# A change to a kernel

A Trainium2 kernel in Tile for eight cores. Each change is traced through the code before it is run; then its result is given, and at the end why.

## The inputs

From the reference program:

~~~python
D_MODEL = 2048
BATCH = 1
SEQ = 512
DEPTH = 1
GRID_W = 64
ROPE_THETA = 10000.0
Q_BLOCK = 128
EPS = 1e-6
HEAD_DIM = 128
HA = 8
HKV = 2
G_A = HA // HKV
HB = 8
QK_NOPE = 128
QK_ROPE = 64
V_DIM = 128
KV_RANK = 512
QK_B = QK_NOPE + QK_ROPE
W_QA = HA * HEAD_DIM
W_KA = HKV * HEAD_DIM
W_VA = HKV * HEAD_DIM
W_QB = HB * QK_B
W_CKV = KV_RANK
W_KPE = QK_ROPE
W_IN = W_QA + W_KA + W_VA + W_QB + W_CKV + W_KPE
MIX_A = HA * HEAD_DIM
MIX_B = HB * V_DIM
MIX_W = MIX_A + MIX_B
D_FF = 4 * D_MODEL
N_MOD = 6
kernel_name = "hybrid_gqa_mla_axialrope_block"
_drawn_inputs = setup_float32
def setup_float32(seed: int = 0) -> dict:
    key = jax.random.key(0)
    ks = jax.random.split(key, 20)
    f = jnp.float32
    def w(k, shape, fan_in):
        return jax.random.normal(k, shape, f) * (fan_in ** -0.5)
    def gain(k, shape):
        return 1.0 + 0.05 * jax.random.normal(k, shape, f)
    L = DEPTH
    return {
        "x": jax.random.normal(ks[0], (BATCH, SEQ, D_MODEL), f),
        "c": jax.random.normal(ks[1], (BATCH, D_MODEL), f),
        "w_ada": w(ks[2], (L, D_MODEL, N_MOD * D_MODEL), D_MODEL),
        "b_ada": 0.02 * jax.random.normal(ks[3], (L, N_MOD * D_MODEL), f),
        "g_pre_attn": gain(ks[4], (L, D_MODEL)),
        "w_in": w(ks[5], (L, D_MODEL, W_IN), D_MODEL),
        "g_q_a": gain(ks[6], (L, HEAD_DIM)),
        "g_k_a": gain(ks[7], (L, HEAD_DIM)),
        "g_ckv": gain(ks[8], (L, KV_RANK)),
        "w_kv_b": w(ks[9], (L, KV_RANK, HB * (QK_NOPE + V_DIM)), KV_RANK),
        "g_out_a": gain(ks[10], (L, MIX_A)),
        "g_out_b": gain(ks[11], (L, MIX_B)),
        "w_out": w(ks[12], (L, MIX_W, D_MODEL), MIX_W),
        "g_post_attn": gain(ks[13], (L, D_MODEL)),
        "g_pre_mlp": gain(ks[14], (L, D_MODEL)),
        "w_mlp_in": w(ks[15], (L, D_MODEL, D_FF), D_MODEL),
        "w_mlp_out": w(ks[16], (L, D_FF, D_MODEL), D_FF),
        "g_post_mlp": gain(ks[17], (L, D_MODEL)),
    }
def setup_float32(seed=0):
    import zlib
    import numpy as np
    out = dict(_drawn_inputs(seed))
    spreads = {}
    factors = {'g_pre_attn': 7.518,
     'g_q_a': 8.0,
     'g_k_a': 8.0,
     'g_ckv': 3.505,
     'g_out_a': 3.224,
     'g_out_b': 3.352}
    for name, (base, spread) in spreads.items():
        noise = np.random.default_rng([zlib.crc32(name.encode()), seed]).standard_normal(out[name].shape)
        drawn = base * np.exp(spread * noise) if base else spread * noise
        out[name] = __import__('jax').numpy.asarray(drawn.astype(out[name].dtype))
    for name, factor in factors.items():
        out[name] = (out[name] * factor).astype(out[name].dtype)
    return out
def setup_inputs():
    return {k: jnp.asarray(v).astype(jnp.bfloat16) for k, v in setup_float32(0).items()}
~~~

## The kernel

This version passes the check below.

~~~python
import numpy as np
import ml_dtypes
import concourse.bass as bass
from concourse import mybir
BF = mybir.dt.bfloat16
F32 = mybir.dt.float32
ALU = mybir.AluOpType
ACT = mybir.ActivationFunctionType
AX = mybir.AxisListType
RG = [list(range(8))]
ALL = ("core_a", "core_b", "hbm")
EPS = 1e-6
def input_shard_spec():
    return {
        "w_kv_b": (None, None, ALL),
        "w_mlp_in": (None, None, ALL),
        "w_mlp_out": (None, ALL, None),
    }
def _rope_np(dim):
    t = np.arange(512)
    row, col = (t // 64).astype(np.float32), (t % 64).astype(np.float32)
    half = dim // 2
    inv = np.float32(10000.0) ** (-np.arange(0, half, 2, dtype=np.float32) / np.float32(half))
    ar, ac = row[:, None] * inv, col[:, None] * inv
    ang = np.concatenate([ar, ar, ac, ac], axis=-1).astype(np.float32)
    def lay(a):
        d = a.shape[1] // 2
        a = a.reshape(4, 16, 8, 2 * d).transpose(0, 2, 1, 3).reshape(4, 128, 2 * d)
        return np.concatenate([a[:, :, 0:d // 2].transpose(1, 0, 2).reshape(128, -1), a[0, :, d:d + d // 2]], 1)
    return lay(np.cos(ang)).astype(np.float32), lay(np.sin(ang)).astype(np.float32)
def kernel(tc, ins, outs):
    nc = tc.nc
    V, S, G, T = nc.vector, nc.scalar, nc.gpsimd, nc.tensor
    out = outs[0]
    def gate(later, *earlier, sync=True):
        kind = mybir.DependencyClass.Sync if sync else mybir.DependencyClass.NoSync
        for e in earlier:
            tc.add_manual_dep(later.ins, e.ins.name, mybir.DependencyInfo(kind, mybir.DependencyReason.DATA), reason="pace")
    p = np.arange(128)
    ident = np.eye(128, dtype=np.float32)
    selY = np.zeros((128, 2, 32), np.float32)
    for t in range(2):
        for i in range(16):
            selY[np.arange(8) * 16 + i, t, t * 16 + i] = 1
    selX = np.zeros((8, 128, 2, 32), np.float32)
    for k in range(8):
        for t in range(2):
            for i in range(16):
                selX[k, 16 * k + i, t, 16 * t + i] = 1
    cb = np.concatenate([ident, selY.reshape(128, -1)], 1).astype(ml_dtypes.bfloat16)
    hh = ((p[:, None] % 16 == p[None, :] % 16) & (p[:, None] // 64 == p[None, :] // 64)).astype(np.float32)
    cosA, sinA = _rope_np(128)
    cosB, sinB = _rope_np(64)
    cf = np.concatenate([np.full((128, 1), 1 / 16, np.float32), hh], 1).astype(np.float32)
    ctab = np.concatenate([cosA, sinA, cosB, sinB], 1).astype(np.float32)
    d_cb = nc.inline_tensor(cb, name="c_bf")
    d_cf = nc.inline_tensor(cf, name="c_f32")
    d_tab = nc.inline_tensor(ctab, name="c_tab")
    d_sx = nc.inline_tensor(selX.reshape(1024, 64).astype(ml_dtypes.bfloat16), name="c_selx")
    pid = nc.sync.partition_id()
    pidg = nc.gpsimd.partition_id()
    import contextlib
    es = contextlib.ExitStack()
    with es:
        sb = es.enter_context(tc.sbuf_pool(name="sb", bufs=1))
        ovp = es.enter_context(tc.sbuf_pool(name="ov", bufs=1))
        psp = es.enter_context(tc.psum_pool(name="ps", bufs=1))
        K = 1024
        def ov(shape, dt, name, kb):
            return ovp.tile(shape, dt, name=name, tag=name, offset=int(kb * K))
        def st(shape, dt=BF, name=None, tag=None, bufs=1):
            return sb.tile(shape, dt, name=name, tag=tag or name, bufs=bufs)
        def ps(name, shape, dt=F32, tag="acc"):
            return psp.tile(shape, dt, name=name, tag=tag, bufs={"acc": 4, "tp": 2, "sm": 2}[tag])
        def xchg(pairs, stream, **kw):
            with tc.collective(replica_groups=RG, shared_outs=[o[:] for o, _ in pairs], sems=len(pairs), stream=stream) as cc:
                incs = [cc.remote_dma_broadcast_einops(o[:], i, remote_sem=s, **kw) for (o, i), s in zip(pairs, cc.sems)]
                trig = list(cc.triggers)
                for (o, _), s, n in zip(pairs, cc.sems, incs):
                    cc.wait_inc(s, n, acquire=[o[:]])
            return trig
        nc.scalar.preload_act_table_set("natural_log_exp_and_others")
        ET = mybir.EngineType
        es.enter_context(tc.manual_schedule(engines={ET.PE, ET.Activation, ET.DVE, ET.Pool}))
        DS = nc.sync.dma_start
        ct = st([128, 16], BF, "ct")
        DS(out=ct[:], in_=ins["c"][0, :].rearrange("(p j) -> p j", j=16))
        consb = st([128, 192], BF, "consb")
        DS(out=consb[:], in_=d_cb[:, :])
        x = ov([128, 4, 2048], BF, "x", 0)
        xin = ins["x"][0].rearrange("(t i s) d -> t s i d", i=16, s=8)
        DS(out=x[:, 0, :], in_=xin[0])
        consf = st([128, 129], F32, "consf")
        wa = ins["w_ada"][0].rearrange("(p j) n -> p j n", j=16)
        ada1 = [ov([128, 4, 512], BF, f"ada1_{k}", 64 + 4 * k) for k in range(4)]
        bsl = st([128, 6], BF, "bsl")
        ba = ins["b_ada"][0]
        for k in range(4):
            DS(out=ada1[k][:, :, 0:256], in_=wa[:, 4 * k:4 * k + 4, bass.ds(pid * 256, 256)])
            DS(out=ada1[k][:, :, 256:512], in_=wa[:, 4 * k:4 * k + 4, bass.ds(pid * 256 + 2048, 256)])
            if k == 0:
                DS(out=consf[:, 0:1], in_=d_cf[:, 0:1])
                DS(out=bsl[:, 0:2], in_=ba[bass.ds(pid * 256, 256)].rearrange("(j p) -> p j", p=128))
                DS(out=bsl[:, 2:4], in_=ba[bass.ds(pid * 256 + 2048, 256)].rearrange("(j p) -> p j", p=128))
                DS(out=bsl[:, 4:6], in_=ins["g_pre_attn"][0, bass.ds(pid * 256, 256)].rearrange("(j p) -> p j", p=128))
        for t in range(1, 4):
            DS(out=x[:, t, :], in_=xin[t])
        eps = st([128, 1], F32, "eps")
        V.memset(eps[:], EPS)
        ones = st([128, 128], BF, "ones")
        V.memset(ones[:], 1.0)
        identb = consb[:, 0:128]
        selYb = consb[:, 128:192].rearrange("p (t m) -> p t m", t=2)
        hhf = consf[:, 1:129]
        s16 = consf[:, 0:1]
        def rstd(o, ss, n, w):
            tmp = st([128, w], F32, "rstdtmp%d" % w, bufs=2)
            S.activation(tmp[:], ss, ACT.Ln, bias=eps[:, 0:1], scale=1.0 / n)
            S.activation(o, tmp[:], ACT.Exp, scale=-0.5)
        ca = st([128, 16], F32, "ca")
        ce = st([128, 16], F32, "ce")
        V.tensor_scalar(ce[:], ct[:], -1.0, 80.0, ALU.mult, ALU.min)
        S.activation(ce[:], ce[:], ACT.Exp)
        V.tensor_scalar(ce[:], ce[:], 1.0, None, ALU.add)
        V.reciprocal(ce[:], ce[:])
        V.tensor_tensor(ca[:], ce[:], ct[:], ALU.mult)
        chi = st([128, 16], BF, "chi")
        clo = st([128, 16], BF, "clo")
        V.tensor_copy(chi[:], ca[:])
        V.tensor_tensor(clo[:], ca[:], chi[:], ALU.subtract)
        chl = st([128, 16, 2], BF, "chl")
        V.tensor_copy(chl[:, :, 0], chi[:])
        V.tensor_copy(chl[:, :, 1], clo[:])
        crep = st([128, 16, 32], BF, "crep")
        V.tensor_copy(crep[:, :, 0:16], chi[:].unsqueeze(2).broadcast_to([128, 16, 16]))
        V.tensor_copy(crep[:, :, 16:32], clo[:].unsqueeze(2).broadcast_to([128, 16, 16]))
        def matvec(tiles, name):
            acc = ps("mv_" + name, [128, 512], tag="sm")
            for k in range(4):
                for q in range(4):
                    T.matmul(acc[32 * q:32 * q + 32, :], lhsT=crep[:, 4 * k + q, :], rhs=tiles[k][:, q, :],
                             start=(k == 0), stop=(k == 3))
            rows = ov([128, 512], F32, "mvrows" + name, {"b0": 147, "b1": 155.25}[name])
            V.tensor_copy(rows[:], acc[:])
            return rows
        n_ev = [0]
        def evac(o, i, scale=None, e=None):
            n_ev[0] += 1
            if e == "S" or (e is None and n_ev[0] % 2):
                if scale is None:
                    return S.copy(o, i)
                return S.activation(o, i, ACT.Copy, scale=scale)
            if scale is None:
                return V.tensor_copy(o, i)
            return V.tensor_scalar(o, i, scale, None, ALU.mult)
        xT = ov([128, 16, 512], BF, "xT", 16)
        ssx = st([128, 4], F32, "ssx")
        rx = st([128, 4], F32, "rx")
        junkx = ov([128, 2048], BF, "junkx", 32)
        junk = st([128, 512], BF, "junk")
        def xsq(t):
            S.activation(junkx[:], x[:, t, :], ACT.Square, accum_out=ssx[:, t:t + 1])
        def xtr(t, gs, e):
            for g in gs:
                tp = ps("xtp", [128, 4, 128], BF, tag="acc")
                for c in range(4):
                    T.transpose(tp[:, c, :], x[:, t, (4 * g + c) * 128:(4 * g + c + 1) * 128], identb)
                evac(xT[:, 4 * g:4 * g + 4, 128 * t:128 * t + 128], tp[:], e=e[g % len(e)])
        xsq(0)
        xtr(0, range(4), "V")
        mps = ps("mps", [128, 4, 2], tag="sm")
        for k in range(4):
            for q in range(4):
                for b in range(4):
                    mpsw = T.matmul(mps[:, b, :], lhsT=ada1[k][:, q, 128 * b:128 * b + 128], rhs=chl[:, 4 * k + q, :],
                                    start=(k + q + b == 0), stop=(k + q + b == 9))
        modp = st([128, 4], F32, "modp")
        V.tensor_tensor(modp[:], mps[:, :, 0], bsl[:, 0:4], ALU.add)
        V.tensor_tensor(modp[:], modp[:], mps[:, :, 1], ALU.add)
        modw = V.scalar_tensor_tensor(modp[:, 2:4], modp[:, 2:4], 1.0, bsl[:, 4:6], ALU.add, ALU.mult)
        modall = st([128, 8, 4], F32, "modall")
        xchg([(modall, modp[:])], None, repeat="R p f -> S p R f")
        for t in range(1, 4):
            xtr(t, range(4), "V")
            xsq(t)
        shbf = st([128, 16], BF, "shbf")
        V.tensor_copy(shbf[:].rearrange("p (r j) -> p r j", j=2), modall[:, :, 0:2])
        shrep = [shbf[:, c:c + 1].broadcast_to([128, 128]) for c in range(16)]
        W = ov([128, 16, 520], BF, "W", 96)
        wi = ins["w_in"][0].rearrange("(c p) n -> p c n", p=128)
        for k in range(2):
            cs = slice(8 * k, 8 * k + 8)
            for d in (DS(out=W[:, cs, 0:64], in_=wi[:, cs, bass.ds(pid * 64 + 1024, 64)]),
                      DS(out=W[:, cs, 64:128], in_=wi[:, cs, bass.ds(pid * 64 + 3072, 64)]),
                      DS(out=W[:, cs, 128:136], in_=wi[:, cs, bass.ds(pid * 8 + 3584, 8)])):
                gate(d, mpsw)
        gqk = st([128, 2, 128], BF, "gqk")
        DS(out=gqk[:, 0, :], in_=ins["g_q_a"][0, :].partition_broadcast(128))
        DS(out=gqk[:, 1, :], in_=ins["g_k_a"][0, :].partition_broadcast(128))
        selX_ = st([128, 2, 32], BF, "selX")
        DS(out=selX_[:].rearrange("p a b -> p (a b)"), in_=d_sx[bass.ds(pid * 128, 128), :])
        tab = ov([128, 480], F32, "tab", 112.5)
        DS(out=tab[:], in_=d_tab[:, :])
        DS(out=W[:, :, 136:264], in_=wi[:, :, bass.ds(pid * 128, 128)])
        DS(out=W[:, :, 264:520], in_=wi[:, :, bass.ds(pid * 192 + 1536, 256)])
        gcol = st([128, 2], BF, "gcol")
        DS(out=gcol[:, 0:1], in_=ins["g_out_a"][0, bass.ds(pid * 128, 128)].unsqueeze(1))
        DS(out=gcol[:, 1:2], in_=ins["g_out_b"][0, bass.ds(pid * 128, 128)].unsqueeze(1))
        gckv = st([128, 4], BF, "gckv")
        DS(out=gckv[:], in_=ins["g_ckv"][0].rearrange("(j p) -> p j", p=128))
        gcolf = st([128, 2], F32, "gcolf")
        gckvf = st([128, 4], F32, "gckvf")
        for c in range(16):
            evac(xT[:, c, :], xT[:, c, :], modall[:, c // 2, 2 + c % 2:3 + c % 2], e="V")
        rstd(rx[:], ssx[:], 2048, 4)
        gtab = [ov([128, 4, 128], F32, f"gtab{k}", 118.5 + 2 * k) for k in range(4)]
        def expand(E, o, k, d, g):
            f = d // 4
            k0 = k * 160 if d == 128 else 320 + k * 80
            row = tab[:, k0:k0 + 4 * f].rearrange("p (t f) -> p t f", f=f)
            col = tab[:, k0 + 4 * f:k0 + 5 * f].unsqueeze(1).broadcast_to([128, 4, f])
            for h, src in enumerate((row, col)):
                for w in range(2):
                    e = 2 * h + w
                    dst = o[:, :, f * e:f * e + f]
                    if g is None:
                        last = E.tensor_copy(dst, src)
                    else:
                        last = E.tensor_tensor(dst, src, g[:, f * e:f * e + f].unsqueeze(1).broadcast_to([128, 4, f]), ALU.mult)
            return last
        tB = [st([128, 4, 64], F32, f"tB{k}") for k in range(2)]
        t_cB, t_sB = tB[0][:], tB[1][:]
        psS = [ps(f"psS{t}", [128, 136]) for t in range(4)]
        bps = ps("bps", [128, 136], tag="sm")
        for c in range(16):
            T.matmul(bps[:], lhsT=shrep[c], rhs=W[:, c, 0:136], start=(c == 0), stop=(c == 15))
            for t in range(4):
                T.matmul(psS[t][:], lhsT=xT[:, c, 128 * t:128 * t + 128], rhs=W[:, c, 0:136], start=(c == 0), stop=(c == 15))
        bias = st([128, 456], F32, "bias")
        S.copy(bias[:, 0:136], bps[:])
        kvs = st([128, 4, 136], BF, "kvs")
        for t in range(4):
            kvw = V.scalar_tensor_tensor(kvs[:, t, :], psS[t][:], rx[:, t:t + 1], bias[:, 0:136], ALU.mult, ALU.add)
        kvg = ov([128, 8, 4, 136], BF, "kvg", 134.5)
        for m in range(2):
            expand(G, tB[m], m, 64, None)
        gtw = []
        for k in range(2):
            for m in range(2):
                gtw.append(expand(V, gtab[2 * k + m], m, 128, gqk[:, k, :]))
        kvtrig = xchg([(kvg, kvs[:])], None, repeat="R p t f -> S p R t f")
        def proj(c0, c1, nm, tag):
            bp = ps("b" + nm, [128, c1 - c0], tag="sm")
            for c in range(16):
                T.matmul(bp[:], lhsT=shrep[c], rhs=W[:, c, c0:c1], start=(c == 0), stop=(c == 15))
            S.copy(bias[:, c0:c1], bp[:])
            def run(t):
                acc = ps("p" + nm, [128, c1 - c0], tag=tag)
                for c in range(16):
                    T.matmul(acc[:], lhsT=xT[:, c, 128 * t:128 * t + 128], rhs=W[:, c, c0:c1], start=(c == 0), stop=(c == 15))
                return acc
            return run
        big = []
        def bulk(first=None, lag=3, **kw):
            d = DS(**kw)
            if first is not None:
                gate(d, first)
            if len(big) >= lag:
                gate(d, big[-lag])
            big.append(d)
            return d
        wkv = st([128, 4, 256], BF, "wkv")
        bulk(first=gtw[1], out=wkv[:], in_=ins["w_kv_b"][0].rearrange("(c p) n -> p c n", p=128))
        wo = ov([128, 2, 2048], BF, "wo", 126.5)
        for h in range(2):
            bulk(first=gtw[1], out=wo[:, h, :], in_=ins["w_out"][0, bass.ds(pid * 128 + 1024 * h, 128), :])
        bcol = st([128, 4, 2], BF, "bcol")
        gcol3 = st([128, 3, 2], BF, "gcol3")
        for k in range(2):
            DS(out=bcol[:, :, k], in_=ba.rearrange("(m d) -> m d", m=6)[2:6, bass.ds(pid * 256 + 128 * k, 128)].rearrange("m p -> p m"))
        for k, nm in enumerate(("g_post_attn", "g_pre_mlp", "g_post_mlp")):
            DS(out=gcol3[:, k, :], in_=ins[nm][0, bass.ds(pid * 256, 256)].rearrange("(j p) -> p j", p=128))
        DS(out=consf[:, 1:129], in_=d_cf[:, 1:129])
        ada2 = []
        for gcp in range(2):
            tiles = [ov([128, 4, 512], BF, f"ada2_{gcp}_{k}", 64 + 16 * gcp + 4 * k) for k in range(4)]
            for k in range(4):
                for mm in range(2):
                    off = 2048 * (2 + 2 * gcp + mm)
                    bulk(out=tiles[k][:, :, 256 * mm:256 * mm + 256], in_=wa[:, 4 * k:4 * k + 4, bass.ds(pid * 256 + off, 256)])
            ada2.append(tiles)
        W1 = [ov([128, 16, 256], BF, f"W1_{k}", 32 + 8 * k) for k in range(4)]
        w1in = ins["w_mlp_in"][0].rearrange("(c p) n -> p c n", p=128)
        def w1load(zw):
            for c in range(16):
                bulk(first={1: zw[0], 2: zw[0], 3: zw[4], 4: zw[5], 5: zw[5], 6: zw[5], 12: hsw[0], 13: hsw[0], 14: hsw[0]}.get(c), out=W1[c // 4][:, 4 * (c % 4):4 * (c % 4) + 4, :], in_=w1in[:, 4 * (c % 4):4 * (c % 4) + 4, 256 * (c // 4):256 * (c // 4) + 256])
        def rope(o, src, ctab_, stab_, D, E, ts, rs=None):
            n = len(ts)
            sl = slice(ts[0], ts[-1] + 1)
            a = st([128, 4, D], F32, "ropeA%d" % D, bufs=1)
            b = st([128, 4, D], F32, "ropeB%d" % D, bufs=1)
            if rs is None:
                E.tensor_tensor(a[:, 0:n], src[:, sl], ctab_[:, sl], ALU.mult)
                E.tensor_tensor(b[:, 0:n], src[:, sl], stab_[:, sl], ALU.mult)
            else:
                for t in ts:
                    E.scalar_tensor_tensor(a[:, t, :], src[:, t, :], rs[:, t:t + 1], ctab_[:, t, :], ALU.mult, ALU.mult)
                    E.scalar_tensor_tensor(b[:, t, :], src[:, t, :], rs[:, t:t + 1], stab_[:, t, :], ALU.mult, ALU.mult)
            f = D // 4
            av = a[:, 0:n].rearrange("p t (h w f) -> p (t h) w f", w=2, f=f)
            bv = b[:, 0:n].rearrange("p t (h w f) -> p (t h) w f", w=2, f=f)
            oview = o[:, sl].rearrange("p t (h w f) -> p (t h) w f", w=2, f=f)
            E.tensor_tensor(oview[:, :, 0, :], av[:, :, 0, :], bv[:, :, 1, :], ALU.subtract)
            E.tensor_tensor(oview[:, :, 1, :], av[:, :, 1, :], bv[:, :, 0, :], ALU.add)
        def tpose4(dst, src, D, e, ts=(0, 1, 2, 3)):
            tp = ps("tp4", [128, 512], BF, tag="tp")
            a, b = 128 * ts[0], 128 * ts[-1] + 128
            for t in ts:
                T.transpose(tp[0:D, 128 * t:128 * t + 128], src(t), identb)
            evac(dst[:, a:b], tp[0:D, a:b], e=e)
        qaf = ov([128, 4, 128], F32, "qaf", 144)
        qproja = proj(136, 264, "qa", "acc")
        ssq = st([128, 4], F32, "ssq")
        rq = st([128, 4], F32, "rq")
        scA = st([128, 4], F32, "scA")
        nscA = st([128, 4], F32, "nscA")
        qar = st([128, 4, 128], BF, "qar")
        def qap(t):
            acc = qproja(t)
            V.scalar_tensor_tensor(qaf[:, t, :], acc[:], rx[:, t:t + 1], bias[:, 136:264], ALU.mult, ALU.add)
            S.activation(junk[:, 0:128], qaf[:, t, :], ACT.Square, accum_out=ssq[:, t:t + 1])
        def qan(ts):
            sl = slice(ts[0], ts[-1] + 1)
            rstd(rq[:, sl], ssq[:, sl], 128, 2)
            S.activation(scA[:, sl], rq[:, sl], ACT.Copy, scale=128 ** -0.5)
            S.activation(nscA[:, sl], rq[:, sl], ACT.Copy, scale=-(128 ** -0.5))
            rope(qar, qaf, gtab[0], gtab[1], 128, V, ts)
        qap(0)
        qap(1)
        qan((0, 1))
        xown = st([128, 2, 512], BF, "xown")
        def xownf(hf, e):
            gp = ps("xo", [128, 512], tag="sm")
            for b in range(2):
                for t in range(2):
                    for a in range(2):
                        g, q = 2 * t + a, 2 * a + b
                        T.matmul(gp[32 * g:32 * g + 32, :], lhsT=selX_[:, b, :], rhs=x[:, 2 * hf + t, 512 * q:512 * q + 512], start=(b == 0), stop=(b == 1))
            evac(xown[:, hf, :], gp[:], e=e)
        qn = st([128, 4, 128], BF, "qn")
        qpf = ov([128, 4, 64], F32, "qpf", 146)
        qprojb = proj(264, 456, "qb", "acc")
        def qbp(t):
            acc = qprojb(t)
            V.scalar_tensor_tensor(qn[:, t, :], acc[:, 0:128], rx[:, t:t + 1], bias[:, 264:392], ALU.mult, ALU.add)
            V.scalar_tensor_tensor(qpf[:, t, :], acc[:, 128:192], rx[:, t:t + 1], bias[:, 392:456], ALU.mult, ALU.add)
        qbp(0)
        qpr = st([128, 4, 64], BF, "qpr")
        ckT = ov([128, 4, 512], BF, "ckT", 151)
        def ckt(c, e):
            tp = ps("tpc", [128, 512], BF, tag="acc")
            for t in range(4):
                for o in range(2):
                    T.transpose(tp[64 * o:64 * o + 64, 128 * t:128 * t + 128], kvg[:, 2 * c + o, t, 64:128], identb)
            evac(ckT[:, c, :], tp[:], gckvf[:, c:c + 1], e=e)
        ssc = st([128, 4], F32, "ssc")
        rc = st([128, 4], F32, "rc")
        def sscf(t):
            S.activation(junk[:, 0:512].rearrange("p (r c) -> p r c", r=8), kvg[:, :, t, 64:128], ACT.Square, accum_out=ssc[:, t:t + 1])
        grp = (pidg // 4) * 2
        kaf = ov([128, 4, 128], F32, "kaf", 149)
        va = st([128, 4, 128], BF, "va")
        kpf = st([128, 4, 64], F32, "kpf")
        G.tensor_copy(kaf[:].rearrange("p t (r c) -> p r t c", r=2), kvg[:, bass.ds(grp, 2), :, 0:64])
        G.tensor_copy(kpf[:].rearrange("p t (r c) -> p r t c", r=8), kvg[:, :, :, 128:136])
        G.tensor_copy(va[:].rearrange("p t (r c) -> p r t c", r=2), kvg[:, bass.ds(grp + 4, 2), :, 0:64])
        G.tensor_copy(gckvf[:], gckv[:])
        kpr = st([128, 4, 64], BF, "kpr")
        rope(kpr, kpf, t_cB, t_sB, 64, G, (0, 1, 2, 3))
        ssk = st([128, 4], F32, "ssk")
        rk = st([128, 4], F32, "rk")
        for t in range(4):
            S.activation(junk[:, 0:128], kaf[:, t, :], ACT.Square, accum_out=ssk[:, t:t + 1])
        rstd(rk[:], ssk[:], 128, 4)
        kar = st([128, 4, 128], BF, "kar")
        ckt(0, "V")
        ckt(1, "V")
        ckt(2, "S")
        ckt(3, "S")
        rope(kar, kaf, gtab[2], gtab[3], 128, V, (0, 1, 2, 3), rk)
        qaT = st([128, 512], BF, "qaT")
        kaT = st([128, 512], BF, "kaT")
        tpose4(qaT[:], lambda t: qar[:, t, :], 128, "V", (0, 1))
        qbp(1)
        rope(qpr, qpf, t_cB, t_sB, 64, G, (0, 1))
        for t in range(4):
            sscf(t)
        tpose4(kaT[:], lambda t: kar[:, t, :], 128, "V")
        rstd(rc[:], ssc[:], 512, 4)
        G.tensor_copy(gcolf[:], gcol[:])
        kvb = st([128, 4, 256], BF, "kvb")
        def kvmm(t, e):
            acc = ps("kvps", [128, 256], tag=("sm", "tp")[t % 2])
            for c in range(4):
                T.matmul(acc[:], lhsT=ckT[:, c, 128 * t:128 * t + 128], rhs=wkv[:, c, :], start=(c == 0), stop=(c == 3))
            evac(kvb[:, t, :], acc[:], rc[:, t:t + 1], e=e)
        kpT = st([64, 512], BF, "kpT")
        knT = st([128, 512], BF, "knT")
        qnT = st([128, 512], BF, "qnT")
        qpT = st([64, 512], BF, "qpT")
        grows = ov([128, 4, 512], BF, "grows", 122.5)
        msend = st([128, 4, 2], F32, "msend")
        msb = st([128, 4, 2], BF, "msb")
        mgb = st([128, 8, 4, 2], BF, "mgb")
        def gates_col(gcp, rows):
            mp = ps("mp", [128, 4], tag="tp")
            for k in range(4):
                T.matmul(mp[:, k:k + 1], lhsT=rows[:, 128 * k:128 * k + 128], rhs=s16, start=True, stop=True)
            V.tensor_tensor(msend[:, 2 * gcp:2 * gcp + 2, :].rearrange("p a b -> p (a b)"), mp[:], bcol[:, 2 * gcp:2 * gcp + 2, :].rearrange("p a b -> p (a b)"), ALU.add)
        def gates_send():
            V.tensor_copy(msb[:, 1, :], msend[:, 1, :])
            V.tensor_tensor(msb[:, 0, :], msend[:, 0, :], gcol3[:, 0, :], ALU.mult)
            V.scalar_tensor_tensor(msb[:, 2, :], msend[:, 2, :], 1.0, gcol3[:, 1, :], ALU.add, ALU.mult)
            zw.append(V.tensor_tensor(msb[:, 3, :], msend[:, 3, :], gcol3[:, 2, :], ALU.mult))
            xchg([(mgb, msb[:])], None, repeat="R p a b -> S p R a b")
        def gates_bc(m, e):
            gp = ps("gp", [128, 512])
            for j in range(4):
                for b in (1, 0):
                    for g in range(4):
                        n = 16 + 16 * b
                        T.matmul(gp[32 * g:32 * g + n, 128 * j:128 * j + 128], lhsT=mgb[:, 4 * (g % 2) + 2 * b + j // 2, m, j % 2:j % 2 + 1].broadcast_to([128, n]),
                                 rhs=identb, start=True, stop=True)
            evac(grows[:, m, :], gp[:], e=e)
        scB = 192 ** -0.5
        rls = st([128, 2, 4], F32, "rls")
        Ps, PTs, oTs, zrs = {}, {}, {}, {}
        def score(u):
            h, t = u // 4, u % 4
            qs = slice(128 * t, 128 * t + 128)
            s_ps = ps("s_ps", [128, 512])
            if h == 0:
                T.matmul(s_ps[:], lhsT=qaT[:, qs], rhs=kaT[:], start=True, stop=True)
            else:
                T.matmul(s_ps[:], lhsT=qnT[:, qs], rhs=knT[:], start=True, stop=False)
                T.matmul(s_ps[:], lhsT=qpT[:, qs], rhs=kpT[:], start=False, stop=True)
            mx = st([128, 1], F32, "mx", bufs=4)
            V.reduce_max(mx[:], s_ps[:], axis=AX.X)
            nm = st([128, 1], F32, "nm", bufs=4)
            V.tensor_scalar(nm[:], mx[:], nscA[:, t:t + 1] if h == 0 else -scB, None, ALU.mult)
            P = st([128, 512], BF, "P", bufs=4)
            ls = st([128, 1], F32, "ls", bufs=8)
            S.activation(P[:], s_ps[:], ACT.Exp, bias=nm[:, 0:1], scale=scA[:, t:t + 1] if h == 0 else scB, accum_out=ls[:, 0:1])
            Ps[u] = (P, ls)
        def trans(u, e):
            h, t = u // 4, u % 4
            P, ls = Ps[u]
            if t % 2 == 0:
                PTs[u // 2] = st([128, 4, 256], BF, "PT", bufs=2)
            tp = ps("tpp", [128, 4, 128], BF, tag="tp")
            for c in range(4):
                T.transpose(tp[:, c, :], P[:, 128 * c:128 * c + 128], identb)
            evac(PTs[u // 2][:, :, 128 * (t % 2):128 * (t % 2) + 128], tp[:], e=e)
            V.reciprocal(rls[:, h, t:t + 1], ls[:])
        def pv(g):
            h = g // 2
            o_ps = ps("o_ps", [128, 256], tag="sm")
            for c in range(4):
                T.matmul(o_ps[:], lhsT=va[:, c, :] if h == 0 else kvb[:, c, 128:256], rhs=PTs[g][:, c, :], start=(c == 0), stop=(c == 3))
            oT = st([128, 256], BF, "oT", bufs=3)
            sq = st([128, 256], BF, "sq", bufs=3)
            V.tensor_scalar(oT[:], o_ps[:], gcolf[:, h:h + 1], None, ALU.mult)
            S.activation(sq[:], o_ps[:], ACT.Square)
            zs = [ov([128, 2050], BF, f"zs{g}{tt}", (134.5, 134.5, 48, 100.25)[g] + 4.03125 * tt) for tt in range(2)]
            oTs[g] = (oT, sq, zs)
        def zproj(g, tt, tag="acc"):
            h = g // 2
            oT, sq, zs = oTs[g]
            t = 2 * (g % 2) + tt
            r = rls[:, h, t:t + 1]
            sp = ps("ssp", [128, 1], tag="tp")
            T.matmul(sp[:], lhsT=sq[:, 128 * tt:128 * tt + 128], rhs=ones[:, 0:1], start=True, stop=True)
            V.tensor_scalar(zs[tt][:, 2048:2049], sp[:], r, r, ALU.mult, ALU.mult)
            V.tensor_copy(zs[tt][:, 2049:2050], ones[:, 0:1])
            for n in range(4):
                acc = ps("zacc", [128, 512], tag=tag)
                T.matmul(acc[:], lhsT=oT[:, 128 * tt:128 * tt + 128], rhs=wo[:, h, 512 * n:512 * n + 512], start=True, stop=True)
                last = evac(zs[tt][:, 512 * n:512 * n + 512], acc[:], r)
            zw.append(last)
        zw, ztrig = [], []
        ZR = [[64, 68.0625, 72.125, 151], [79.9375, 83.96875, 112.5, 116.53125]]
        def zsend(hf):
            pairs = []
            for h in range(2):
                zs = oTs[2 * h + hf][2]
                zr = [ov([128, 2050], BF, f"zr{h}{hf}{tt}", ZR[hf][2 * h + tt]) for tt in range(2)]
                pairs += [(zr[tt], zs[tt][:]) for tt in range(2)]
                zrs[2 * h + hf] = zr
            ztrig.extend(xchg(pairs, "z", rearrange="R (S i) c -> S (R i) c"))
        def row_ss(src):
            ss = st([128, 1], F32, "rr", bufs=2)
            S.activation(junk[:], src, ACT.Square, accum_out=ss[:])
            return ss
        def row_sum(ss):
            hp = ps("hp", [128, 1], tag="tp")
            T.matmul(hp[:], lhsT=hhf, rhs=ss[:], start=True, stop=True)
            return hp
        def rstdb(o, ss, b):
            tmp = st([128, 1], F32, "rstdtmp1", bufs=2)
            S.activation(tmp[:], ss, ACT.Ln, bias=b[:, 0:1], scale=1.0 / 2048)
            S.activation(o, tmp[:], ACT.Exp, scale=-0.5)
        x1s, h2g, hsw = {}, {}, []
        htrig = []
        def post(hf):
            ssz = ps("ssz", [128, 2], tag="tp")
            psz = []
            for h in range(2):
                zr = zrs[2 * h + hf]
                pz = ps(f"pz{h}", [128, 512], tag="sm")
                def pzmm(tt):
                    for b in range(2):
                        for a in range(2):
                            g, q = 2 * tt + a, 2 * a + b
                            T.matmul(pz[32 * g:32 * g + 32, :], lhsT=selYb[:, b, :], rhs=zr[tt][:, 512 * q:512 * q + 512], start=(b == 0), stop=(b == 1))
                pzmm(0)
                for tt in range(2):
                    for b in range(2):
                        for g in (2 * tt, 2 * tt + 1):
                            T.matmul(ssz[32 * g:32 * g + 32, h:h + 1], lhsT=selYb[:, b, :], rhs=zr[tt][:, 2048:2049], start=(b == 0), stop=(b == 1))
                pzmm(1)
                psz.append(pz)
            za = ov([128, 512], F32, f"za{hf}", (149, 108.375)[hf])
            S.copy(za[:], psz[0][:])
            lab = st([128, 2], F32, "lab", bufs=2)
            S.activation(lab[:], ssz[:], ACT.Ln, bias=eps[:, 0:1], scale=1.0 / 1024)
            ebias = st([128, 1], F32, "ebias", bufs=2)
            V.tensor_scalar(ebias[:], ssz[:, 1:2], EPS / 1024, EPS * EPS, ALU.mult, ALU.add)
            rat = st([128, 1], F32, "rat", bufs=2)
            V.tensor_tensor(rat[:], lab[:, 1:2], lab[:, 0:1], ALU.subtract)
            S.activation(rat[:], rat[:], ACT.Exp, scale=0.5)
            zt = ov([128, 512], F32, f"zt{hf}", 155)
            zl = V.scalar_tensor_tensor(zt[:], za[:], rat[:, 0:1], psz[1][:], ALU.mult, ALU.add)
            zw.append(zl)
            yield
            rz = st([128, 1], F32, "rz", bufs=2)
            ss = row_ss(zt[:])
            V.tensor_tensor(zt[:], zt[:], grows[:, 0, :], ALU.mult)
            yield
            hp = row_sum(ss)
            rstdb(rz[:], hp[:], ebias)
            x1 = ov([128, 512], F32, f"x1_{hf}", 151 + 2 * hf)
            V.scalar_tensor_tensor(x1[:], zt[:], rz[:, 0:1], xown[:, hf, :], ALU.mult, ALU.add)
            x1s[hf] = x1
            r2 = st([128, 1], F32, "r2", bufs=2)
            ss = row_ss(x1[:])
            V.tensor_tensor(zt[:], x1[:], grows[:, 2, :], ALU.mult)
            yield
            hp = row_sum(ss)
            rstdb(r2[:], hp[:], eps)
            h2 = st([128, 512], BF, "h2", bufs=1)
            V.scalar_tensor_tensor(h2[:], zt[:], r2[:, 0:1], grows[:, 1, :], ALU.mult, ALU.add)
            yield
            tp = ps("h2tp", [128, 4, 128], BF, tag="tp")
            for j in range(4):
                T.transpose(tp[:, j, :], h2[:, 128 * j:128 * j + 128], identb)
            hs = st([128, 4, 128], BF, "h2s", bufs=2)
            for t in range(2):
                hl = V.tensor_copy(hs[:].rearrange("p j (q t i) -> p j q t i", q=4, t=2)[:, :, :, t, :], tp[:, :, 64 * t:64 * t + 64].rearrange("p j (q i) -> p j q i", q=4))
            hsw.append(hl)
            hg = ov([128, 8, 4, 128], BF, f"h2g{hf}", (88, 134.5)[hf])
            htrig.extend(xchg([(hg, hs[:])], "h", repeat="R p j f -> S p R j f"))
            h2g[hf] = hg
        uT = ov([128, 8, 512], BF, "uT", 142.5625)
        def mlp1(hf, m):
            acc = ps("uacc", [128, 256])
            for q in range(4):
                for j in range(4):
                    kc = 4 * q + j
                    T.matmul(acc[:].rearrange("p (r f) -> p r f", r=8), lhsT=W1[m // 2][:, kc, 128 * (m % 2):128 * (m % 2) + 128],
                             rhs=h2g[hf][:, :, j, 32 * q:32 * q + 32], start=(kc == 0), stop=(kc == 15))
            ur = st([128, 256], BF, "ur", bufs=2)
            S.activation(ur[:].rearrange("p (t r i) -> p r t i", t=2, r=8), acc[:].rearrange("p (r t i) -> p r t i", r=8, t=2), ACT.Relu)
            V.tensor_tensor(uT[:, m, 256 * hf:256 * hf + 256], ur[:], ur[:], ALU.mult)
        yrs, ypss = {}, {}
        yst, ylast = {}, [None]
        def ysend(tt):
            xchg([(yrs[1, n, tt], yst[1, n, tt][:]) for n in range(4)], "y", rearrange="R (S i) c -> S (R i) c")
        def mlp2(hf, n, tt, mid=None):
            if hf == 0:
                if tt == 0:
                    yst[hf, n] = ov([128, 2, 512], BF, f"ys{hf}{n}", 64 + 2 * n)
                dst = yst[hf, n][:, tt, :]
            else:
                yst[hf, n, tt] = ov([128, 512], BF, f"ys{hf}{n}{tt}", 64 + 2 * n + tt)
                dst = yst[hf, n, tt][:]
            t = 2 * hf + tt
            w = 256 if (hf, n, tt) == (1, 3, 1) else 512
            for c in range(0, 512, w):
                acc = ps("yacc", [128, w])
                for m in range(8):
                    T.matmul(acc[:], lhsT=uT[:, m, 128 * t:128 * t + 128], rhs=W2[m // 4][:, m % 4, 512 * n + c:512 * n + c + w], start=(m == 0), stop=(m == 7))
                    if m == 4 and mid is not None:
                        next(mid, None)
                ylast[0] = evac(dst[:, c:c + w], acc[:], e="V" if w < 512 else None)
            if hf == 1:
                yrs[hf, n, tt] = ov([128, 512], BF, f"yr{hf}{n}{tt}", 72 + 2 * n + tt)
            elif tt == 1:
                yr = ov([128, 2, 512], BF, f"yr{hf}{n}", 72 + 2 * n)
                xchg([(yr, yst[hf, n][:])], "y", rearrange="R (S i) t c -> S (R i) t c")
                for k in range(2):
                    yrs[hf, n, k] = yr[:, k, :]
        def ysum(hf, ns, tts):
            if (hf, tts[0]) not in ypss:
                yps = ps(f"Y{hf}{tts[0]}", [128, 512], tag="sm")
                for tt in tts:
                    ypss[hf, tt] = yps
            for n in ns:
                for tt in tts:
                    g, b = 2 * tt + n // 2, n % 2
                    T.matmul(ypss[hf, tt][32 * g:32 * g + 32, :], lhsT=selYb[:, b, :], rhs=yrs[hf, n, tt] if hf == 0 else yrs[hf, n, tt][:], start=(b == 0), stop=(b == 1))
        def final(hf, tts):
            lo, hi = 64 * tts[0], 64 * tts[-1] + 64
            sl = slice(lo, hi)
            nm = f"{hf}{tts[0]}"
            yps = ypss[hf, tts[0]]
            ry = st([128, 1], F32, "ry", bufs=2)
            ss = st([128, 1], F32, "rr", bufs=2)
            S.activation(junk[sl, :], yps[sl, :], ACT.Square, accum_out=ss[sl, :])
            of = ov([128, 512], F32, f"of{nm}", 104 + 2 * (hf + tts[0]))
            V.tensor_tensor(of[sl, :], yps[sl, :], grows[sl, 3, :], ALU.mult)
            yield
            hp = ps("hp", [128, 1], tag="tp")
            T.matmul(hp[sl, :], lhsT=hhf[sl, sl], rhs=ss[sl, :], start=True, stop=True)
            tmp = st([128, 1], F32, "rstdtmp1", bufs=2)
            S.activation(tmp[sl, :], hp[sl, :], ACT.Ln, bias=eps[sl, 0:1], scale=1.0 / 2048)
            S.activation(ry[sl, :], tmp[sl, :], ACT.Exp, scale=-0.5)
            r0 = 256 * hf + 128 * tts[0]
            w = 256 if (hf, tts[0]) == (1, 1) else 512
            pairs = []
            for c in range(0, 512, w):
                ob = ov([128, w], BF, f"ob{nm}{c}", 110 + hf + tts[0] + c / 512)
                V.scalar_tensor_tensor(ob[sl, :], of[sl, c:c + w], ry[sl, 0:1], x1s[hf][sl, c:c + w], ALU.mult, ALU.add)
                og = ov([128, 8, w], BF, f"og{nm}{c}", ((112.5, 134.5)[hf] if tts[0] == 0 else 32) + 8 * c / 512)
                pairs.append((og[sl], ob[sl, :]))
            xchg(pairs, "o", repeat="R p f -> S p R f")
            if (hf, tts[0]) == (1, 0):
                yield
            for k, (og, _) in enumerate(pairs):
                for j, tt in enumerate(tts):
                    for q in range(4):
                        eng = (nc.sync, nc.scalar)[q % 2] if tts == [1] else nc.sync
                        c = 512 * q + k * w
                        d = eng.dma_start(out=out[0, r0 + 128 * j:r0 + 128 * j + 128, c:c + w].rearrange("(i r) c -> i r c", r=8),
                                      in_=og[64 * j + 16 * q:64 * j + 16 * q + 16, :, :])
                        if (hf, tts[0]) == (1, 0):
                            gate(d, ylast[0])
        W2 = [ov([128, 4, 2048], BF, f"W2_{k}", 16 * k) for k in range(2)]
        w2in = ins["w_mlp_out"][0].rearrange("(c p) n -> p c n", p=128)
        def w2load(k):
            for m in range(4):
                bulk(first=htrig[-1] if k == 0 and m < 3 else None, out=W2[k][:, m, :], in_=w2in[:, 4 * k + m, :])
        score(0)
        kvmm(0, "S")
        kvmm(1, "S")
        score(1)
        kvmm(2, "V")
        kvmm(3, "V")
        tpose4(kpT[:], lambda t: kpr[:, t, :], 64, "S")
        tpose4(qnT[:], lambda t: qn[:, t, :], 128, "V", (0, 1))
        tpose4(qpT[:], lambda t: qpr[:, t, :], 64, "V", (0, 1))
        tpose4(knT[:], lambda t: kvb[:, t, 0:128], 128, "S")
        trans(0, "V")
        score(4)
        trans(1, "V")
        score(5)
        rows0 = matvec(ada2[0], "b0")
        pv(0)
        xownf(0, "S")
        trans(4, "S")
        zproj(0, 0)
        trans(5, "V")
        pv(2)
        zproj(0, 1)
        rows1 = matvec(ada2[1], "b1")
        zproj(2, 0)
        gates_col(0, rows0)
        zproj(2, 1)
        zsend(0)
        gates_col(1, rows1)
        gates_send()
        p0, p1 = post(0), post(1)
        qap(2)
        next(p0, None)
        gates_bc(0, "V")
        gates_bc(2, "S")
        next(p0, None)
        gates_bc(1, "S")
        next(p0, None)
        qap(3)
        next(p0, None)
        xownf(1, "S")
        next(p0, None)
        w1load(zw)
        w2load(0)
        qan((2, 3))
        qbp(2)
        tpose4(qaT[:], lambda t: qar[:, t, :], 128, "V", (2, 3))
        score(2)
        score(3)
        qbp(3)
        w2load(1)
        rope(qpr, qpf, t_cB, t_sB, 64, G, (2, 3))
        mlp1(0, 0)
        trans(2, "S")
        trans(3, "V")
        tpose4(qnT[:], lambda t: qn[:, t, :], 128, "S", (2, 3))
        tpose4(qpT[:], lambda t: qpr[:, t, :], 64, "V", (2, 3))
        pv(1)
        score(6)
        score(7)
        mlp1(0, 1)
        zproj(1, 0)
        trans(6, "S")
        trans(7, "V")
        mlp1(0, 2)
        zproj(1, 1)
        pv(3)
        mlp1(0, 3)
        zproj(3, 0)
        mlp1(0, 4)
        zproj(3, 1)
        zsend(1)
        gates_bc(3, "S")
        for m in range(5, 8):
            mlp1(0, m)
        next(p1, None)
        for k in range(4):
            mlp2(0, k // 2, k % 2)
            next(p1, None)
        for k in range(4):
            mlp2(0, 2 + k // 2, k % 2)
        mlp1(1, 0)
        mlp1(1, 1)
        ysum(0, range(4), [0, 1])
        f0 = final(0, [0, 1])
        next(f0, None)
        mlp1(1, 2)
        next(f0, None)
        for m in range(3, 8):
            mlp1(1, m)
        for n in range(4):
            mlp2(1, n, 0)
        ysend(0)
        mlp2(1, 0, 1)
        ysum(1, range(4), [0])
        f1 = final(1, [0])
        next(f1, None)
        mlp2(1, 1, 1, f1)
        mlp2(1, 2, 1)
        mlp2(1, 3, 1)
        ysend(1)
        next(f1, None)
        ysum(1, range(3), [1])
        ysum(1, [3], [1])
        for _ in final(1, [1]):
            pass
~~~

## The check

Each version is built for the chip and then run in the instruction-level simulator with its race detector on. The run must end, and the outputs must be finite and agree with the reference within bounds. A version can fail by a data race, a semaphore race, a deadlock, NaN or inf, wrong values, a read of memory that it has not written, or a refusal by the build. The simulator fills memory that was never written with NaN and refuses most reads of bytes that still belong to an earlier tile. Tile gives a tile its slot at its first write; tiles of one tag take their slots in the order in which the code first writes them, while other ready work may be reordered; a deadlock over slots is found when the kernel is built.

## Change 1, to the kernel above

~~~diff
--- before.py
+++ after.py
@@ -635,7 +635,7 @@
             S.activation(tmp[sl, :], hp[sl, :], ACT.Ln, bias=eps[sl, 0:1], scale=1.0 / 2048)
             S.activation(ry[sl, :], tmp[sl, :], ACT.Exp, scale=-0.5)
             r0 = 256 * hf + 128 * tts[0]
-            w = 256 if (hf, tts[0]) == (1, 1) else 512
+            w = 512
             pairs = []
             for c in range(0, 512, w):
                 ob = ov([128, w], BF, f"ob{nm}{c}", 110 + hf + tts[0] + c / 512)
@@ -647,11 +647,10 @@
                 yield
             for k, (og, _) in enumerate(pairs):
                 for j, tt in enumerate(tts):
-                    for q in range(4):
+                    for q in range(2):
                         eng = (nc.sync, nc.scalar)[q % 2] if tts == [1] else nc.sync
-                        c = 512 * q + k * w
-                        d = eng.dma_start(out=out[0, r0 + 128 * j:r0 + 128 * j + 128, c:c + w].rearrange("(i r) c -> i r c", r=8),
-                                      in_=og[64 * j + 16 * q:64 * j + 16 * q + 16, :, :])
+                        d = eng.dma_start(out=out[0, r0 + 128 * j:r0 + 128 * j + 128, 1024 * q:1024 * q + 1024].rearrange("(i r) (b c) -> b i r c", r=8, b=2),
+                                          in_=og[64 * j + 32 * q:64 * j + 32 * q + 32, :, :])
                         if (hf, tts[0]) == (1, 0):
                             gate(d, ylast[0])
         W2 = [ov([128, 4, 2048], BF, f"W2_{k}", 16 * k) for k in range(2)]
~~~

### Trace

1. The diff, hunk by hunk.
 - Hunk 1: in `final`, `w` is 512 in every call. Only `final(1, [1])` alters: its two `ob`/`og` pairs become one, so `xchg(pairs, "o", ...)` takes one semaphore where it took two.
 - Hunk 2: the store loop goes from four `q` of 512 columns to two of 1024. The DRAM side becomes `"(i r) (b c) -> b i r c"` and the SBUF side 32 partitions of `og`. All three calls of `final` are touched. No PSUM tile or pool tag changes.

2. Space in the `(1,1)` call. `ob110` sits at 110+1+1 = 112 KiB and is 512×2 = 1 KiB, so 112 to 113. Before, the halves lay at 112 and 112.5, together the same bytes. `og` is 8×512×2 = 8 KiB at 32 KiB, so 32 to 40; before, 32 to 36 and 36 to 40. The footprint is identical, and Tile tracks the earlier tiles there (W2 second half at 16 to 32 ends below it).

3. Is `ob` fully written, and is `og` filled before it is stored? With `w = 512` the loop `range(0, 512, 512)` runs once, c = 0. `V.scalar_tensor_tensor(ob[sl, :], of[sl, 0:512], ...)` writes 64 rows, `sl` = 64 to 127. `of[sl, :]` and `x1s[1][sl, 0:512]` are 512 wide. `cc.wait_inc(s, n, acquire=[o[:]])` covers the one `og[sl]`, with `sems=len(pairs)` = 1. The stores follow it. `final(1,[0])` already uses one pair on stream "o", so no count is left over. Closed.

4. Do the stores put values in the right place? Old: partitions 64j+16q to +15 go to columns 512q, row 8i+r from `og[.., r, :]`. New: partition 64j+32q+16b+i goes to columns 1024q+512b+c.
 - q=0, b=0: partitions 0 to 15, columns 0 to 511.
 - q=0, b=1: partitions 16 to 31, columns 512 to 1023.
 - q=1, b=1: partitions 48 to 63, columns 1536 to 2047.
 These are old q = 0, 1 and 3. For `tts=[1]`, `pairs` has one entry, j = 0, and `sl` makes `og[sl]` the exchanged tile, yet the store indexes `og` itself by 64j with `tt` = 1. `for k, (og, _) in enumerate(pairs)` rebinds `og` to `og[sl]`, so 64·0 is relative to row 64. Rows r0 = 256+128 = 384. Coverage is whole, and no element is written twice.

5. Shapes: the destination is [2,16,8,512], the source [32,8,512]; both hold 131072 elements. Is a differing rank refused? `DS(out=x[:, 0, :], in_=xin[0])` moves [8,16,2048] into [128,2048], so the passing code already has the builder split the partition axis into 8×16. Rank difference alone closes.

6. How many dims does the split pattern need? Destination strides: b 512, i 16384, r 2048, c 1. Since 16384 = 8×2048, i and r fold to [2048,128], giving (2, 128, 512). The source is 32 partitions with a contiguous run of 4096. To walk both with common counts, the source needs 2, 16, 8, 512 and the destination also 2, 16, 8, 512: four dims. The old store needed 16, 8, 512: three.

7. Does any plain DMA of the passing code need four? `xin[0]` needs 8, 16, 2048. `W[:, cs, 0:64]` needs 128, 8, 64; W1 128, 4, 256. Loads that could be one four-dim transfer are split: `ada1[k][:, :, 0:256]` and `[:, :, 256:512]` are two DMAs (p, j, half, n otherwise), and `bcol` is looped over k. No plain `dma_start` has four common dims; the four- and five-letter patterns appear only in the einops collective. The Trainium skill does not give a dim limit for a plain DMA copy, so refusal is an inference from this consistent splitting, not proved by a line.

8. Does the SBUF side otherwise mis-address? The Trainium skill's DMA page warns that an SBUF pattern whose later dim steps whole partitions is mis-addressed. `og[64*j+32*q : +32]` itself steps partitions in dim 0 only; after the 2×16 split a later dim would step partitions. The load of x has the same need and is stated to give right values, so this weighs less than step 6.

9. Queues: for `tts == [1]`, q=0 goes to `nc.sync` and q=1 to `nc.scalar`, both HWDGE. The destinations are disjoint column halves, so no race. `gate(d, ylast[0])` still runs per store.

10. Forecast: values, space and semaphores hold. The riskiest new access is the store, which needs four common dims where every plain DMA needs at most three. The likeliest failure is a builder refusal of that pattern; otherwise it passes.

Verdict before the run: the build refuses it (chance of passing: 40 in 100).

### Result

The version passed the check.

## Why change 1 passed

A near version read memory that it had not written, or went out of bounds:

~~~text
concourse.bass_interp.WorkerFailure: Worker process crashed during simulation: 1 (exit code 1), 2 (exit code 1), 3 (exit code 1), 5 (exit code 1), 6 (exit code 1), 8 (exit code 1)
Worker 1 raised ValueError: og000_2034: access pattern [[65536, 2], [512, 128], [1, 512]] at element offset 0, with 2-byte elements, spans bytes [0, 131072) of each partition, counted from the tensor's first byte there, but the tensor's bytes there are [0, 8192). On trn2 a run past the end does not wrap into the next partition: it lands on whatever is allocated after the tensor in the same one. Keep the access inside the tensor, or allocate one tensor that covers the whole range
[cut]
~~~

From that version to this one:

~~~diff
--- before.py
+++ after.py
@@ -651,5 +651,5 @@
                         eng = (nc.sync, nc.scalar)[q % 2] if tts == [1] else nc.sync
                         d = eng.dma_start(out=out[0, r0 + 128 * j:r0 + 128 * j + 128, 1024 * q:1024 * q + 1024].rearrange("(i r) (b c) -> b i r c", r=8, b=2),
-                                          in_=og[64 * j + 32 * q:64 * j + 32 * q + 32, :, :].rearrange("(b i) r c -> b i r c", b=2))
+                                          in_=og[64 * j + 32 * q:64 * j + 32 * q + 32, :, :])
                         if (hf, tts[0]) == (1, 0):
                             gate(d, ylast[0])
~~~

The place most likely to break is the SBUF side of the new store. The DRAM side is cut into `"(i r) (b c) -> b i r c"`, that is [2, 16, 8, 512], while the source is `in_=og[64 * j + 32 * q:64 * j + 32 * q + 32, :, :]`, [32, 8, 512]. Only its dim 0 steps partitions: 32 of them, each with 8×512 = 4096 elements. In element order, partition 16b+i supplies block b, row group i, so 16 to 31 go to the second 512 columns, as the old `q` = 1 store did.

The near version cut the source as well, with `.rearrange("(b i) r c -> b i r c", b=2)`. Dim 0 then steps 16 partitions (16×4096 = 65536), and i and r fold into `[512, 128]`, a later dim. The message counts that as 128×512×2 = 131072 bytes inside one partition of a tensor holding 8192 there. The SBUF and DMA pages of the Trainium skill give the rule: partitions come from dim 0 alone, later steps stay in the partition, and blocking belongs in separate DMAs or on the DRAM side. Leaving `og` uncut is what satisfies it.

The merged exchange also holds: one pair, one semaphore, and the same bytes for `ob` and `og`.

On a chip. No chip run of this version is shown, and a pass in the simulator leaves that open.

The trace in hindsight. Steps 6 and 7 went wrong. Step 6 counts correctly, but "To walk both with common counts" assumed that source and destination must be cut alike; no printed line or page says so, nor that four such dims are refused. Step 7 then read a dim limit into the split loads of `ada1` and `bcol`, which by themselves show only how they were written, and the four-letter pattern `"(t i s) d -> t s i d"` does stand in a plain load. Step 8 found the decisive fact, that `og` "steps partitions in dim 0 only", but undid it by supposing a 2×16 cut of the source that this code does not contain. The cited page itself permits blocking on the DRAM side. `DS(out=x[:, 0, :], in_=xin[0])` showed the idiom: an uncut [128, 2048] SBUF side against an [8, 16, 2048] DRAM side, noted in step 5, though nothing printed shows the builder splitting the partition axis as that step says.

Step 2 is right that W2 ends at 32 KiB, but it left out the tiles on the bytes themselves: the last earlier one on 32 to 40 KiB is `W1_0`, and `ob` at 112 to 113 also meets `og000` from 112.5. Step 4's mapping is right. Step 9's last sentence is false for the `tts == [1]` call it discusses: `gate(d, ylast[0])` runs only in `final(1, [0])`. Step 1 overlooks that the tags `ob11256` and `og11256` disappear.

To carry over. When several DMAs between SBUF and DRAM are merged into one, check that the SBUF pattern still takes all its partitions from dim 0 and that only the DRAM side is cut into blocks, then match the two in element order.
